# A change to a kernel

A Trainium2 kernel in raw Bass. Each change is traced through the code before it is run; then its result is given, and at the end why.

## The inputs

From the reference program:

~~~python
D_MODEL = 1024
BATCH = 1
SEQ = 512
DEPTH = 1
DEC_BATCH = 8
DEC_SEQ = 4
PAST_LEN = 1024
PAGE_SIZE = 128
GLA_HEADS = 4
GLA_DK = 64
GLA_DV = 128
GLA_GATE_RANK = 16
GLA_TAU = 16.0
GLA_CHUNK = 16
GLA_WIDTH = GLA_HEADS * GLA_DV
NSA_HEADS = 8
NSA_KV_GROUPS = 2
NSA_REP = NSA_HEADS // NSA_KV_GROUPS
NSA_DH = 64
NSA_WIDTH = NSA_HEADS * NSA_DH
KV_WIDTH = NSA_KV_GROUPS * NSA_DH
CMP_STRIDE = 16
CMP_LEN = 2 * CMP_STRIDE
SEL_BLOCK = 64
SEL_PER = SEL_BLOCK // CMP_STRIDE
SEL_TOP_N = 16
WINDOW = 512
Q_BLOCK = 64
D_FF = 2816
CONV_W = 3
RMS_EPS = 1e-6
BIG = 1e30
IN_SIZES = (GLA_HEADS * GLA_DK, GLA_HEADS * GLA_DK, GLA_WIDTH, GLA_GATE_RANK, GLA_WIDTH,
            NSA_WIDTH, KV_WIDTH, KV_WIDTH, KV_WIDTH, KV_WIDTH, KV_WIDTH, KV_WIDTH, 3 * NSA_HEADS)
D_IN = sum(IN_SIZES)
kernel_name = "hymba_gla_nsa_convffn_step"
~~~

The reference program's inputs, by name, type and shape:

~~~text
x_prompt: float32 [1, 512, 1024]
x_sample: float32 [8, 4, 1024]
cache_kv: float32 [1, 80, 128, 4, 2, 64]
cache_win: float32 [1, 8, 512, 2, 2, 64]
state_gla: float32 [1, 8, 4, 64, 128]
state_conv: float32 [1, 8, 2, 2816]
page_table: int32 [8, 8]
c_prompt: float32 [1, 1024]
c_sample: float32 [8, 1024]
norm1: float32 [1, 1024]
norm2: float32 [1, 1024]
w_ada: float32 [1, 1024, 6144]
b_ada: float32 [1, 6144]
w_in: float32 [1, 1024, 2856]
w_gla_a: float32 [1, 16, 256]
b_gla_a: float32 [1, 256]
gla_norm: float32 [1, 512]
q_norm: float32 [1, 64]
kc_norm: float32 [1, 64]
ks_norm: float32 [1, 64]
kw_norm: float32 [1, 64]
w_ck: float32 [1, 32, 64, 64]
w_cv: float32 [1, 32, 64, 64]
nsa_norm: float32 [1, 512]
w_out: float32 [1, 1024, 1024]
w_up: float32 [1, 1024, 2816]
w_gate: float32 [1, 1024, 2816]
conv_w: float32 [1, 3, 2816]
conv_b: float32 [1, 2816]
w_down: float32 [1, 2816, 1024]
~~~

## The kernel

This version passes the check below. Parts that the changes do not touch are left out, as marked.

~~~python
from contextlib import ExitStack
import numpy as np
import concourse.bass as bass
from concourse import mybir
F32 = mybir.dt.float32
I32 = mybir.dt.int32
F32R = mybir.dt.float32r
ALU = mybir.AluOpType
ACT = mybir.ActivationFunctionType
AX = mybir.AxisListType
P = 128
D = 1024
KD = D // P
SEQ = 512
NB = 8
TS = 4
NS = NB * TS
# ... lines 18 to 21 left out
QT = SEQ // P
# ... lines 23 to 40 left out
DF = 2816
FT = DF // P
EPS = 1e-6
BIG = 1e30
SEQS = 1 + NB
# ... lines 46 to 76 left out
    at, cols = 0, {}
# ... lines 78 to 126 left out
class Steps:
    def __init__(self, eng, sem):
        self.eng, self.sem, self.base, self.n, self.i, self.per = eng, sem, 0, 0, None, 0
    def mark(self, ins):
        ins.then_inc(self.sem, 1)
        self.n += 1
    def settle(self):
        at = self.base + self.n
        self.eng.wait_ge(self.sem, at if self.i is None else self.i * self.per + at)
    def link(self, ins):
        self.mark(ins)
# ... lines 138 to 143 left out
def hybrid_layer(nc, A, out, cst):
    scr_gate = nc.dram_tensor("scr_gate", (2, G * R, TS, 3, PAIRS), F32, kind="Internal").ap()
    scr_o = nc.dram_tensor("scr_o", (NB, G, R, TS, DH), F32, kind="Internal").ap()
    with ExitStack() as ctx:
        def sb(name, shape, dt=F32):
            return ctx.enter_context(nc.sbuf_tensor(name, shape, dt))
        def sem(name):
            return ctx.enter_context(nc.semaphore(name))
        ctx.enter_context(nc.allow_non_contiguous_dma(reason="small gathers of gates and scalars"))
        twin = [ctx.enter_context(nc.psum_tensor(f"bank{n}", [P, 2, 512], F32)) for n in ("01", "23", "47", "56")]
        bank = [twin[n][:, h, :] for n, h in ((0, 0), (0, 1), (1, 0), (1, 1), (2, 0), (3, 0), (3, 1), (2, 1))]
        wide = twin[3]
        span = [b[:, :, :].rearrange("p h n -> p (h n)")[:, 512 - HALF:512 - HALF + TOK] for b in twin]
        shapes = {
            "feat": [P, KD, TOK],
# ... lines 159 to 161 left out
            "qk": [P, R + 4, TOK],
# ... lines 163 to 165 left out
        with ExitStack() as scope:
            feat, ring, z, gr, qk, room, cs = [scope.enter_context(nc.sbuf_tensor(n, sh, F32)) for n, sh in shapes.items()]
        same_place = {n: sb(n + "_r", sh, F32R) for n, sh in shapes.items()}
        qT, kT = qk[:, 0:R, :], qk[:, R:R + 4, :]
# ... lines 170 to 173 left out
        mod = sb("mod", [P, 6 * KD, SEQS])
        gain = sb("gain", [P, KD, SEQS])
        cols = sb("cols", [P, 74])
        conv = sb("conv", [P, FT, 20])
# ... lines 178 to 185 left out
        def at(a, *shape, rows=P):
            n = 1
            for s in shape:
                n *= s
            v = room[0:rows, a:a + n]
            if len(shape) == 2:
                return v.rearrange("p (a b) -> p a b", b=shape[1])
            if len(shape) == 3:
                return v.rearrange("p (a b c) -> p a b c", b=shape[1], c=shape[2])
            return v
        def const(name, rows=P):
            return cs[0:rows, CC[name][0]:CC[name][1]]
        def spread(ap, n):
            return ap.unsqueeze(len(ap.shape)).to_broadcast(list(ap.shape) + [n])
        def among(ap, n):
            return ap.unsqueeze(1).to_broadcast([ap.shape[0], n] + list(ap.shape[1:]))
        def per_seq(ap):
            return ap.rearrange("p (b t) -> p b t", t=TS) if len(ap.shape) == 2 \
                else ap.rearrange("p k (b t) -> p k b t", t=TS)
# ... lines 205 to 211 stand in the diff
        silu = at(3584, H, TOK)
        arow = [at(n, 512) for n in (1408, 256, 1408, 18608)]
        qn = at(14000, TILES, G * R * DH)
        sqj = at(2560, 768)
        gqk = at(3328, 4, TOK)
        gaT = at(5504, TOK, rows=16)
        la, lt = at(6048, TILES, 256), at(7328, TILES, 256)
# ... lines 219 to 225 left out
        oTs, attS = at(8320, H, NS), at(8448, H, NS, rows=NS)
        S = at(0, 2, DV)
        att, kdT, kdsT, utmp = at(256, 2, 2, P), at(768, 2, P), at(1024, 2, P, rows=NS), at(1280, DV)
        s0 = at(16560, NB, 2, DV)
        vm = [at(6048, 4, H * DV, rows=NS), at(9696, 4, H * DV, rows=NS)]
        wga, bga = at(11264, 256, rows=16), at(11520, 256, rows=1)
# ... lines 232 to 243 left out
        sc = [z[:, n, Z_Q:Z_Q + SEQ] for n in range(4)] + [feat[:, n, 0:SEQ] for n in range(4)]
# ... lines 245 to 247 left out
        dsel, dwin = at(7168, PAST + NS, rows=PR), at(8224, WIN + NS, rows=PR)
        dpt = at(8768, 15, PR)
        kraw, dksq, dkrs, dkcn, dvT = [at(9728 + 126 * n, 2, NCS) for n in range(5)]
        dvc = at(10360, 2, P, rows=NCS)
        qbd = at(10616, 2, G, R * TS)
        pc, pg, pb = [at(10688 + 64 * n, NCS, rows=PR) for n in range(3)]
        pb = pb[:, 0:14]
        peq = at(10832, 14, rows=PR)
        drop = at(10848, NSEL, rows=PR)
        dsm = at(10864, 20, rows=PR)
        dacc = at(10888, PAIRS * P, rows=PR)
        gdec = at(13464, 3, PAIRS, rows=PR)
        act = at(0, FT, TOK)
        yT = cv = zf[:, 0:2 * TOK].rearrange("p (a b) -> p a b", a=2)
        cin = zf[:, 1088:1088 + 2 * NB * 6].rearrange("p (a b) -> p a b", a=2)
        utail = zf[:, 1184:1184 + FT * 18].rearrange("p (f c) -> p f c", c=18)
        ustage = cs[0:18, LATE:LATE + DF]
        def act_high(k):
# ... lines 266 to 269 left out
            if k < 20:
                return at(FT * TOK, 3, TOK)[:, k - 17, :]
            return cs[:, LATE + DF + (k - 20) * TOK:LATE + DF + (k - 19) * TOK]
# ... lines 273 to 275 left out
        feat_f, qk_f = feat[:, :, :].rearrange("p a b -> p (a b)"), qk[:, :, :].rearrange("p a b -> p (a b)")
        PARTS = [(0, KD), (KD, 2 * KD), (2 * KD, FT)]
# ... lines 278 to 285 left out
            c = k // KD
            low, high = down_part(s, c)
            w = slice((k - PARTS[c][0]) * P, (k - PARTS[c][0] + 1) * P)
            return low[:, w], high[:, w]
        ld_cond, ld_rows, ld_const, ld_consts, ld_x, ld_frows, ld_small = map(
            sem, ("ld_cond", "ld_rows", "ld_const", "ld_consts", "ld_x", "ld_frows", "ld_small"))
        ld_place = [sem(f"ld_place{n}") for n in range(4)]
# ... lines 293 to 299 stand in the diff
            sem, ("qsq_ok", "qss_ok", "qrs_ok", "qn_ok", "q_t", "qT_ok", "k_t", "kT_ok", "kv_ok"))
        gexp_ok, gate_ok = map(sem, ("gexp_ok", "gate_ok"))
        la_out, la_ok, lal_ok, lag_ok, b_out, dl_ok, ex_ok, glaq_ok = map(
            sem, ("la_out", "la_ok", "lal_ok", "lag_ok", "b_out", "dl_ok", "ex_ok", "glaq_ok"))
        dec_ok, keyc_ok, att_out, att_ok, o_out, o_ok = map(
            sem, ("dec_ok", "keyc_ok", "att_out", "att_ok", "o_out", "o_ok"))
        ld_s0, vm_ok, sg_out, sg_ok = map(sem, ("ld_s0", "vm_ok", "sg_out", "sg_ok"))
        gla_over, ld_wk, ld_wv = map(sem, ("gla_over", "ld_wk", "ld_wv"))
        bd_zero = [sem("bd_zero_k"), sem("bd_zero_v")]
        st, st_y = sem("st"), sem("st_y")
        st_gla, st_gate = sem("st_gla"), sem("st_gate")
        cmp_pe, cmp_dve, cmp_act = map(sem, ("cmp_pe", "cmp_dve", "cmp_act"))
        cs_out, cs_ok, ce_ok, cp_ok, cpt_out, cpt_ok = map(
            sem, ("cs_out", "cs_ok", "ce_ok", "cp_ok", "cpt_out", "cpt_ok"))
        hb_free, hb_ok, s_out, s_ok, e_ok, f_ok, t_out, ta_ok, td_ok = map(
            sem, ("hb_free", "hb_ok", "s_out", "s_ok", "e_ok", "f_ok", "t_out", "ta_ok", "td_ok"))
        pv_out, op_out, osq_ok, ov_ok, ss_out, orr_ok, mg_t, ones_ok = map(
            sem, ("pv_out", "op_out", "osq_ok", "ov_ok", "ss_out", "orr_ok", "mg_t", "ones_ok"))
        ld_k, ld_kw, v_free, passed = [sem("ld_k0"), sem("ld_k1")], sem("ld_kw"), sem("v_free"), sem("passed")
        ld_v, dt_out, dt_act, dq_ok = map(sem, ("ld_v", "dt_out", "dt_act", "dq_ok"))
        da_pe, da_dve, da_act = map(sem, ("da_pe", "da_dve", "da_act"))
        st_o, ld_o = map(sem, ("st_o", "ld_o"))
        mx_act, mx_dve, mx_t, mx_ok = map(sem, ("mx_act", "mx_dve", "mx_t", "mx_ok"))
        gs_ok, init_ok = sem("gs_ok"), sem("init_ok")
        ld_w = [sem(f"ld_w{k}") for k in range(2)]
        ld_u = [[sem(f"ld_u{k}{j}") for j in range(2)] for k in range(2)]
        ld_d = [[sem(f"ld_d{k}{c}") for c in range(3)] for k in range(2)]
        w_high_ok, w_split, u_high_ok, u_split, d_high_ok, d_split = map(
            sem, ("w_high_ok", "w_split", "u_high_ok", "u_split", "d_high_ok", "d_split"))
        fh_ok, fl_ok, ah_ok, al_ok = map(sem, ("fh_ok", "fl_ok", "ah_ok", "al_ok"))
        y_ok, res_ok, a_ok = [[sem(f"{n}_ok{k}") for k in range(2)] for n in ("y", "res", "a")]
        y_out, yt_out = map(sem, ("y_out", "yt_out"))
        u_out, cv_ok, cvd_ok, gel_ok = map(sem, ("u_out", "cv_ok", "cvd_ok", "gel_ok"))
        ut_t, ut_ok = sem("ut_t"), sem("ut_ok")
        dve_steps, act_steps = sem("dve_steps"), sem("act_steps")
# ... lines 335 to 340 left out
        def pt_home(u):
            r, br, t, g = ATT[u]
            first = pt[br][g][:, t * P:(t + 1) * P]
            return bass.AP(tensor=first.tensor, offset=first.offset, ap=[first.ap[0], [384, t + 1], [1, P]])
        DONE = []
        done_a = done_u = done_s = 0
        for n, item in enumerate(STREAM):
            mine = [u for u in UNITS if u[1] == n]
# ... lines 349 to 354 stand in the diff
            return arow[(0 if m < 4 else 2) + m % 2]
        def stream_slot(n):
            p = PLACE[n]
            return ring[:, p, :] if p < 2 else zf[:, (p - 2) * SLOT:(p - 1) * SLOT]
        def loaded(n):
            return ld_place[PLACE[n]], 16 * PLACE[:n + 1].count(PLACE[n])
        def unit_bank(n):
# ... lines 362 to 381 left out
        def _(sp):
# ... lines 383 to 386 left out
            sp.dma_start(cond[0:KD, :], A["c_prompt"].rearrange("s (k p) -> (s k) p", p=P)).then_inc(ld_cond, 16)
            sp.dma_start(cond[KD:SEQS * KD, :], A["c_sample"].rearrange("s (k p) -> (s k) p", p=P)).then_inc(ld_cond, 16)
            sp.dma_start(cs[:, 0:FIRST], cst[:, 0:FIRST]).then_inc(ld_const, 16)
            for name, first, n in (("norm1", 0, 8), ("norm2", 8, 8), ("b_ada", 16, 48), ("gla_norm", 66, 4)):
                sp.dma_start(rows[first:first + n, :],
                             A[name].rearrange("l (k p) -> (l k) p", p=P)).then_inc(ld_rows, 16)
            for name, row in (("kc_norm", 64), ("q_norm", 65)):
                for g in range(G):
                    sp.dma_start(rows[row:row + 1, g * DH:(g + 1) * DH], A[name]).then_inc(ld_rows, 16)
            nsa_rows = A["nsa_norm"].rearrange("l (g r d) -> (l r) g d", g=G, r=R)
            for g in range(G):
                sp.dma_start(rows[70:74, g * DH:(g + 1) * DH], nsa_rows[:, g, :]).then_inc(ld_rows, 16)
            w_ada = A["w_ada"].rearrange("l (k p) n -> (l p) k n", p=P)
            w_in = A["w_in"].rearrange("l (k p) n -> (l p) k n", p=P)
            for n, item in enumerate(STREAM):
                former = [m for m in range(n) if PLACE[m] == PLACE[n]]
                if former:
                    sp.wait_ge(*DONE[former[-1]])
                c0, width = (item[1] * 512, 512) if item[0] == "a" else item[1:]
                sp.dma_start(stream_slot(n)[:, 0:KD * width].rearrange("p (k n) -> p k n", k=KD),
                             (w_ada if item[0] == "a" else w_in)[:, :, c0:c0 + width]).then_inc(loaded(n)[0], 16)
# ... lines 408 to 419 stand in the diff
                    sp.dma_start(frows[19:20, :], A["conv_b"]).then_inc(ld_frows, 16)
                    sp.dma_start(wga[:, :], A["w_gla_a"][0]).then_inc(ld_small, 16)
                    sp.dma_start(bga[:, :], A["b_gla_a"]).then_inc(ld_small, 16)
                    for j, name in enumerate(("ks_norm", "kw_norm")):
                        sp.dma_start(kgain[:, j, :], A[name][0].partition_broadcast(P)).then_inc(ld_small, 16)
                    sp.dma_start(table[:, :],
                                 A["page_table"].rearrange("b n -> (b n)").unsqueeze(0)).then_inc(ld_small, 16)
                    sp.dma_start(cs[:, FIRST:CW], cst[:, FIRST:CW]).then_inc(ld_consts, 16)
            for kv, name, done, ld in ((1, "w_cv", DONE[-2], ld_wv), (0, "w_ck", DONE[-1], ld_wk)):
                sp.wait_ge(*done)
                for g in range(G):
                    sp.dma_start(wc[kv][g * DH:(g + 1) * DH, :, g * DH:(g + 1) * DH],
                                 A[name][0].rearrange("j d e -> d j e")).then_inc(ld, 16)
# ... lines 433 to 436 left out
            cache = A["cache_kv"].rearrange("l n p a g d -> (l n) p (a g d)")
            window = A["cache_win"].rearrange("l b (t p) a g d -> (l b) p t (a g d)", p=P)
            def page_numbers(i, s):
                return [sp.value_load(table[0:1, bass.ds(i * 2 * PAGES + (s * PAGES + n), 1)],
                                      min_val=0, max_val=A["cache_kv"].shape[1] - 1) for n in range(PAGES)]
# ... lines 442 to 470 left out
            w_out = A["w_out"][0]
            sp.wait_ge(da_pe, 8 * (PAIRS - 1) + 3)
            primed(sp, v_free, PAIRS)
            sp.dma_start(x[:, 0:QT, :], A["x_prompt"].rearrange("b (t p) d -> (b p) t d", p=P)).then_inc(ld_x, 16)
            sp.dma_start(x[0:NS, QT, :], A["x_sample"].rearrange("b t d -> (b t) d")).then_inc(ld_x, 16)
# ... lines 476 to 486 left out
            w_ug = [A[n][0].rearrange("(k p) n -> p k n", p=P) for n in ("w_up", "w_gate")]
            for n in range(FT):
# ... lines 489 to 492 left out
            w_down = A["w_down"][0].rearrange("(k p) n -> p k n", p=P)
            y_p, y_s = out[0].rearrange("b (t p) d -> (b p) t d", p=P), out[1].rearrange("b t d -> (b t) d")
            def load_down(n):
                for c, (k0, k1) in enumerate(PARTS):
                    if n == 0:
                        sp.wait_ge(u_out, 2 * (FT - 2) + c + 1)
                    elif n == 1:
                        sp.wait_ge(u_out, 2 * FT)
# ... lines 501 to 517 left out
                store_result(n)
            sp.wait_ge(st, 16 * 12)
            sp.wait_ge(st_y, 16 * (2 + 2 * KD))
            sp.wait_ge(st_gla, 32)
            sp.wait_ge(st_gate, 16 * NB)
            sp.wait_ge(st_o, GD + 16 * 2 * NB)
            for s in (ld_cond, ld_const, ld_consts):
                sp.wait_ge(s, 16)
# ... lines 526 to 531 stand in the diff
            pool.wait_ge(o_ok, 2 * QT)
            for b in range(NB // 2):
                pool.tensor_scalar(vm[0][:, b, :], z[0:NS, QT, 0:H * DV], const("seqmask", NS)[:, b:b + 1], None,
                                   ALU.mult).then_inc(vm_ok, 1)
            pool.wait_ge(sg_out, 2)
            for b in range(NB // 2):
                pool.tensor_scalar(vm[1][:, b, :], z[0:NS, QT, 0:H * DV],
                                   const("seqmask", NS)[:, NB // 2 + b:NB // 2 + b + 1], None,
# ... lines 540 to 589 left out
            for k in range(5, KD):
                pool.wait_ge(fh_ok, 9 + k + 1)
                pool.tensor_tensor(rounded(feat[:, k, 0:SEQ]), feat[:, k, 0:SEQ], high_part(qk[:, k, 0:SEQ]),
                                   ALU.subtract).then_inc(fl_ok, 1)
            for n in range(1, FT):
# ... lines 595 to 598 left out
                    pool.wait_ge(d_high_ok, 3 * n + c + 1)
                    pool.tensor_tensor(rounded(low), low, high_part(high), ALU.subtract).then_inc(d_split, 1)
        @block.tensor
        def _(pe):
            def flip(dst, src, n=P):
                return pe.transpose(dst, src, ident[0:n, 0:n])
            pe.wait_ge(ld_const, 16)
            pe.wait_ge(ld_rows, 16 * 10)
# ... lines 607 to 620 stand in the diff
            def ada_group(m):
                n = STREAM.index(("a", m))
                pe.wait_ge(*loaded(n))
                w = stream_slot(n)[:, 0:KD * 512].rearrange("p (k n) -> p k n", k=KD)
                if m == 4:
                    pe.wait_ge(unit_act, EARLY // 2)
                    pe.wait_ge(unit_dve, EARLY // 2)
                if m >= 2:
                    pe.wait_ge(mod_ok, m - 1)
                for k in range(KD):
                    band = slice((k % 4) * BAND, (k % 4 + 1) * BAND)
                    last = pe.matmul(ada_bank(m)[band, :], cT[:, k, :], w[:, k, :],
                                     start=(k < 4), stop=(k >= 4), skip_group_check=True)
                last.then_inc(ada_out, 1)
            def ada_flip(m):
                pe.wait_ge(ada_row, m + 1)
                for e in range(4):
                    last = pe.matmul(ada_bank(m)[:, e * SEQS:(e + 1) * SEQS], ada_rows(m)[:, e * P:(e + 1) * P],
                                     const("fold"), start=True, stop=True)
                last.then_inc(ada_t, 1)
            def unit_product(u):
# ... lines 642 to 648 left out
                if kind == "t":
                    t = dst[1]
                    for k in range(KD):
                        last = pe.matmul(b[0:ROWS[t], 0:width], feat[:, k, t * P:t * P + ROWS[t]],
                                         w[:, k, 0:width], start=(k == 0), stop=(k == KD - 1))
                else:
                    for k in range(KD):
                        last = pe.matmul(b[0:width, :], w[:, k, c0:c0 + width], feat[:, k, 0:SEQ],
                                         start=(k == 0), stop=(k == KD - 1))
# ... lines 658 to 663 stand in the diff
                                             w[:, k, c0:c0 + width], feat[:, k, SEQ:TOK],
# ... lines 665 to 683 stand in the diff
            pe.wait_ge(ld_small, 80)
            pe.wait_ge(samp_ok, 2)
            pe.wait_ge(ld_consts, 16)
            for t in range(TILES):
                dst = bank[4 + t // 2][0:ROWS[t], (t % 2) * 256:(t % 2 + 1) * 256]
                pe.matmul(dst, gaT[:, t * P:t * P + ROWS[t]], wga[:, :], start=True, stop=False)
                last = pe.matmul(dst, const("tri", 1)[:, 0:ROWS[t]], bga[:, :], start=False, stop=True)
            last.then_inc(la_out, 1)
            unit_product(EARLY)
            unit_product(EARLY + 1)
            ada_group(4)
# ... lines 695 to 704 left out
            ada_flip(4)
            ada_group(5)
            pe.wait_ge(glaq_ok, 1)
            for step in range(2 * QT):
# ... lines 709 to 715 left out
                flip(bank[4][:, 2 * P:3 * P], keyc[u][:, NCH - 1, :]).then_inc(att_out, 1)
                if step in (1, 3):
                    ada_flip(5 + step // 2)
                    ada_group(6 + step // 2)
                unit_product(EARLY + 4 + step)
                if step == 5:
                    ada_flip(7)
                    ada_group(8)
# ... lines 724 to 743 left out
            for p in range(2):
                last = flip(bank[6][0:NS, p * P:(p + 1) * P], kds[:, p, :])
# ... lines 746 to 760 left out
            for h in range(H):
                last = flip(bank[6][0:NS, h * P:(h + 1) * P], oTs[:, h, :])
# ... lines 763 to 773 left out
            for m in range(9, 12):
                ada_flip(m - 1)
                ada_group(m)
            ada_flip(11)
# ... lines 778 to 781 left out
            for r in range(R):
                for t in range(QT):
                    last = flip(bank[4 + r][:, t * P:(t + 1) * P], qn[:, t, r * P:(r + 1) * P])
                last.then_inc(q_t, 1)
            for r in range(R):
                last = flip(bank[0][:, r * NS:(r + 1) * NS], qn[0:NS, QT, r * P:(r + 1) * P], NS)
            last.then_inc(q_t, 1)
            pe.wait_ge(kv_ok, 1)
            for j, c in enumerate((Z_KC, Z_VC, Z_KS, Z_KW)):
                pe.wait_ge(qT_ok, j + 1)
                for t in range(QT):
                    last = flip(bank[4 + j][:, t * P:(t + 1) * P], z[:, t, c:c + P])
                last.then_inc(k_t, 1)
            for j, c in enumerate((Z_KS, Z_KW)):
                last = flip(bank[1][:, j * NS:(j + 1) * NS], z[0:NS, QT, c:c + P], NS)
# ... lines 797 to 799 left out
            pe.wait_ge(mod_ok, 12)
# ... lines 801 to 808 left out
            flip(bank[7][:, 0:P], vrep.rearrange("p a b -> p (a b)")).then_inc(cmp_pe, 1)
# ... lines 810 to 822 left out
            for t in range(QT):
# ... lines 824 to 829 left out
                for g in range(G):
                    last = flip(bank[4 + u][:, g * P:(g + 1) * P],
# ... lines 832 to 842 left out
            def weights(n):
                for u in (2 * n, 2 * n + 1):
# ... lines 845 to 848 left out
                    for k in range(t + 1):
                        last = flip(bank[4 + u % 2][:, k * P:(k + 1) * P], sc[u % 8][:, k * P:(k + 1) * P])
# ... lines 851 to 889 left out
            for k, n in enumerate((2, 3, 5, 6)):
                for t in range(QT):
                    last = flip(bank[n][:, t * P:(t + 1) * P], z[:, t, k * P:(k + 1) * P])
                last.then_inc(mg_t, 1)
            def piece(i, v):
# ... lines 895 to 901 left out
                for q in range(4):
                    src = kwin[:, q, :] if w == 6 else kpage[:, (w // 3) * 4 + q, (w % 3) * P:(w % 3 + 1) * P]
                    last = flip(bank[v % 2][:, q * P:(q + 1) * P], src)
                last.then_inc(dt_out, 1)
            def sample_turn(i, following):
# ... lines 907 to 932 left out
                for s in range(2):
                    last = flip(bank[3][0:NCS, s * P:(s + 1) * P], dvT[:, s, :])
# ... lines 935 to 952 left out
                for k, src in enumerate(srcs):
                    last = flip(wide[0:src.shape[-1], k // 8, (k % 8) * PR:(k % 8 + 1) * PR], src, PR)
# ... lines 955 to 973 left out
            pe.wait_ge(mx_ok, H)
# ... lines 975 to 979 left out
            for k in range(KD):
                last = flip(bank[7][:, k * NS:(k + 1) * NS], z[0:NS, QT, k * P:(k + 1) * P], NS)
            last.then_inc(mx_t, 1)
            def split_product(dst, high, low, x_high, x_low, first, last):
                pe.matmul(dst, rounded(high), rounded(x_high), start=first, stop=False)
                pe.matmul(dst, rounded(high), rounded(x_low), start=False, stop=False)
                return pe.matmul(dst, rounded(low), rounded(x_high), start=False, stop=last)
            def product(first, n, halfway):
                m, s = KD * first + n, n % 2
                if not first:
                    primed(pe, w_split, n + 1)
                behind(pe, y_ok[s], KD * first + 2 * (n // 2))
                for half in (slice(0, HALF), slice(HALF, TOK)):
                    if half.start:
                        halfway()
                    for k in range(FT if first else KD):
                        if first and n == 0 and half.start == 0:
                            pe.wait_ge(al_ok, k + 1)
                        if first and half.start == 0 and k % KD == 0:
                            pe.wait_ge(d_split, 3 * n + k // KD + 1)
                        if first:
                            (low, high), x_high, x_low = down_tile(s, k), act_high(k), act[:, k]
                        else:
                            w = slice(k * P, (k + 1) * P)
                            high, low, x_high, x_low = w_high[s][:, w], w_low[s][:, w], qk[:, k], feat[:, k]
                        last = split_product(span[s][:, half], high, low, x_high[:, half], x_low[:, half],
                                             k == 0, k == (FT if first else KD) - 1)
                last.then_inc(y_out, 1)
            def result_flips(first, n):
                s = n % 2
                pe.wait_ge(y_ok[s], KD * first + 2 * (n // 2) + 2)
                behind(pe, res_ok[s], KD * first + 2 * (n // 2))
                for t in range(QT):
                    flip(bank[4 + s][:, t * P:(t + 1) * P], yT[:, s, t * P:(t + 1) * P])
                flip(bank[6 + s][0:NS, 0:P], yT[:, s, SEQ:TOK]).then_inc(yt_out, 1)
            def tail_flips(a, b):
                for f in range(a, b):
                    if f == 4 * QT:
                        pe.wait_ge(ut_ok, 2)
                    last = flip(bank[4 + (f // 4) % 4][0:18, (f % 4) * P:(f % 4 + 1) * P], utail[:, f, :])
                    if f % 4 == 3 or f == FT - 1:
                        last.then_inc(ut_t, 1)
            pe.wait_ge(fl_ok, 9)
            for n in range(KD):
                product(0, n, lambda: result_flips(0, n - 1) if n else None)
            result_flips(0, KD - 1)
# ... lines 1026 to 1031 stand in the diff
                behind(pe, a_ok[s], n // 2)
                for j in range(2):
                    pe.wait_ge(u_split, 2 * n + j + 1)
                    for half in (slice(0, HALF), slice(HALF, TOK)):
                        for k in range(KD):
                            w = slice(k * P, (k + 1) * P)
                            last = split_product(span[2 * s + j][:, half], u_high[s][j][:, w], u_low[s][j][:, w],
                                                 qk[:, k, half], feat[:, k, half], k == 0, k == KD - 1)
                    last.then_inc(u_out, 1)
            pe.wait_ge(a_ok[0], FT // 2)
            def tails():
                pe.wait_ge(a_ok[1], FT // 2)
                pe.wait_ge(gel_ok, FT)
                tail_flips(0, 4 * QT)
            product(1, 0, tails)
            tail_flips(4 * QT, FT)
# ... lines 1048 to 1052 left out
        def _(act_eng):
            a = act_eng
            steps = Steps(a, act_steps)
            def root(dst, src, scale):
                steps.link(a.activation(dst, src, ACT.Ln, bias=eps[0:src.shape[0]], scale=scale))
                return a.activation(dst, dst, ACT.Exp, scale=-0.5)
            a.wait_ge(ld_cond, 32)
            a.activation(cexp, cond, ACT.Exp, scale=-1.0).then_inc(cexp_ok, 1)
            a.wait_ge(ld_const, 16)
            def norm_roots(turn):
                for t in range(TILES):
# ... lines 1064 to 1072 stand in the diff
                a.activation(home, unit_bank(n)[0:home.shape[0], 0:home.shape[-1]], ACT.Copy).then_inc(unit_act, 1)
            for n in range(0, EARLY, 2):
                unit_out_of_bank(n)
            a.wait_ge(la_ok, 2)
            for rows_, tiles in ((P, slice(0, QT)), (NS, slice(QT, TILES))):
                v = lt[0:rows_, tiles, :]
                steps.link(a.activation(v, la[0:rows_, tiles, :], ACT.Abs))
                steps.link(a.activation(v, v, ACT.Exp, scale=-1.0))
                a.activation(v, v, ACT.Ln, bias=1.0).then_inc(lal_ok, 1)
# ... lines 1082 to 1084 left out
            for dst, src, sign in ((qe, qe, 1.0), (qg, bT, 1.0), (kes, tail, -1.0), (kds, kds, 1.0),
                                   (ebl, bT[:, :, P - 1:SEQ:P], 1.0), (efac, efac, 1.0),
                                   (ebs, tail[:, :, TS - 1::TS], 1.0)):
                last = a.activation(dst, src, ACT.Exp, scale=sign)
            last.then_inc(ex_ok, 1)
            a.wait_ge(glaq_ok, 1)
            def decays(step):
# ... lines 1092 to 1094 left out
                for c in range(NCH):
                    n = (c + 1) * CH
                    last = a.activation(decay[u][:, c, 0:n], bT[:, p, t * P:t * P + n], ACT.Exp,
                                        bias=ref[:, p, t, c:c + 1], scale=-1.0)
# ... lines 1099 to 1121 left out
            a.activation(gates[:, 0:QT, :], z[:, 0:QT, Z_NG:ZW], ACT.Exp, scale=-1.0)
            a.activation(gates[0:NS, QT, :], z[0:NS, QT, Z_NG:ZW], ACT.Exp, scale=-1.0).then_inc(gexp_ok, 1)
            for r in range(R):
                a.wait_ge(q_t, r + 1)
                a.activation(qT[:, r, 0:SEQ], bank[4 + r][:, :], ACT.Copy, scale=qgain[:, 0:1]).then_inc(qT_ok, 1)
            a.wait_ge(q_t, R + 1)
            a.activation(qT[:, :, SEQ:TOK], bank[0][:, 0:R * NS].rearrange("p (r n) -> p r n", r=R), ACT.Copy,
                         scale=qgain[:, 0:1]).then_inc(qT_ok, 1)
            a.activation(silu, gr[:, :, :], ACT.Exp, scale=-1.0).then_inc(mx_act, 1)
# ... lines 1131 to 1145 left out
            def expo(n):
                for u in (2 * n, 2 * n + 1):
# ... lines 1148 to 1151 left out
                    a.activation(sc[u % 8][:, 0:w], sc[u % 8][:, 0:w], ACT.Exp, bias=smn[:, u % 8:u % 8 + 1],
                                 scale=-1.0, accum_out=srs[:, u % 8:u % 8 + 1]).then_inc(e_ok, 1)
# ... lines 1154 to 1166 left out
            expo(0)
            for n in range(NU // 2):
                if n + 1 < NU // 2:
                    expo(n + 1)
                transposed(n)
                if n % 8 == 2 and n >= 8:
                    out_squares(n // 8 - 1)
            out_squares(R - 1)
# ... lines 1175 to 1186 stand in the diff
                a.activation(piece_home(v // 7, v % 7), bank[v % 2][:, :], ACT.Copy).then_inc(dt_act, 1)
            def sample_turn(i, following):
                def pieces(lo, hi):
                    if following:
                        for v in range(lo, hi):
                            piece(i + 1, v)
                a.wait_ge(da_pe, i * 8 + 4)
                root(dkrs, bank[2][:, 0:2 * NCS].rearrange("p (s n) -> p s n", s=2), 1.0 / DH).then_inc(da_act, 1)
                pieces(0, 2)
                primed(a, da_dve, i * 10 + 6)
                a.activation(pc, pc, ACT.Exp, bias=dsm[:, 0:1], scale=-1.0, accum_out=dsm[:, 1:2]).then_inc(da_act, 1)
                pieces(2, 14)
                primed(a, da_dve, i * 10 + 8)
                a.activation(dsel, dsel, ACT.Exp, bias=dsm[:, 2:3], scale=-1.0, accum_out=dsm[:, 4:5])
                a.activation(dwin, dwin, ACT.Exp, bias=dsm[:, 3:4], scale=-1.0, accum_out=dsm[:, 5:6]).then_inc(da_act, 1)
# ... lines 1202 to 1223 left out
                a.wait_ge(ld_w[n % 2], 48 * (n // 2 + 1))
                behind(a, y_out, n - 1)
                a.activation(rounded(w_high[n % 2]), w_raw[n % 2], ACT.Copy).then_inc(w_high_ok, 1)
            def rounded_up(n):
                for j in range(2):
                    a.wait_ge(ld_u[n % 2][j], 16 * (n // 2 + 1))
                    a.activation(rounded(u_high[n % 2][j]), u_low[n % 2][j], ACT.Copy).then_inc(u_high_ok, 1)
            rounded_up(0)
# ... lines 1232 to 1237 stand in the diff
                up = span[2 * s]
                taps = conv[:, n, :]
                inp = cin[:, s, :].rearrange("p (b c) -> p b c", c=6)
                a.wait_ge(u_out, 2 * n + 1)
                behind(a, a_ok[s], n // 2)
                steps.mark(a.activation(inp[:, :, 2:6], per_seq(up[:, SEQ:TOK]), ACT.Copy))
                steps.mark(a.activation(inp[:, :, 0:2], taps[:, 0:16].rearrange("p (b c) -> p b c", c=2), ACT.Copy))
                a.activation(utail[:, n, 0:2], up[:, SEQ - 2:SEQ], ACT.Copy)
                a.activation(cv[:, s, :], up, ACT.Identity, bias=taps[:, 19:20],
                             scale=taps[:, 18:19]).then_inc(cv_ok, 1)
# ... lines 1248 to 1259 left out
            for n in range(FT):
                if n + 1 < FT:
# ... lines 1262 to 1266 left out
            rounded_act(FT - 1)
# ... lines 1268 to 1270 left out
        def _(v):
# ... lines 1272 to 1288 left out
            def norm_rows(turn):
                v.wait_ge(rstd_ok, turn + 1)
                for t in range(TILES):
                    m = ROWS[t]
                    v.tensor_scalar(xn[0:m, t, :], x[0:m, t, :], nss[0:m, t:t + 1], None, ALU.mult).then_inc(xn_ok, 1)
            def norm(turn):
                first = 3 * KD * turn
                v.wait_ge(mod_ok, 4 if turn == 0 else 12)
# ... lines 1297 to 1311 stand in the diff
                v.tensor_copy(ada_rows(m), ada_bank(m)[:, :]).then_inc(ada_row, 1)
            def mod_group(m):
                v.wait_ge(ada_t, m + 1)
                v.tensor_tensor(mod[:, 4 * m:4 * m + 4, :],
                                ada_bank(m)[:, 0:4 * SEQS].rearrange("p (e c) -> p e c", c=SEQS),
                                spread(cols[:, 16 + 4 * m:20 + 4 * m], SEQS), ALU.add).then_inc(mod_ok, 1)
            def unit_out_of_bank(n):
                home = unit_home(UNITS[n])
                v.wait_ge(unit_out, n + 1)
                v.tensor_copy(home, unit_bank(n)[0:home.shape[0], 0:home.shape[-1]]).then_inc(unit_dve, 1)
            ada_row_out(0)
            norm_rows(0)
            for m in range(1, 4):
                ada_row_out(m)
# ... lines 1326 to 1335 stand in the diff
                                  bank[7][:, 0:4 * NS].rearrange("p (j n) -> p j n", j=4)).then_inc(samp_ok, 1)
                if n == 9:
                    v.wait_ge(samp_out, 2)
                    v.tensor_copy(gaT[:, SEQ:TOK], bank[6][0:16, 0:NS])
                    v.tensor_copy(gr[:, :, SEQ:TOK],
                                  bank[6][:, NS:5 * NS].rearrange("p (j n) -> p j n", j=4)).then_inc(samp_ok, 1)
            v.wait_ge(la_out, 1)
# ... lines 1343 to 1509 left out
            def block_weights(t):
# ... lines 1511 to 1515 left out
                bias = const("cbias")[:, t * 256:(t + 1) * 256].rearrange("p (h n) -> p h n", n=32)
                for g in range(G):
                    last = v.tensor_tensor(s[:, g * R:(g + 1) * R, :],
                                           bank[u + 2 * g][:, 0:P].rearrange("p (h n) -> p h n", n=32),
                                           bias[:, g * R:(g + 1) * R, :], ALU.add)
# ... lines 1521 to 1565 left out
            def out_columns(r):
                v.wait_ge(pv_out, 2 * r + 2)
                v.tensor_scalar(feat[:, H + r, 0:SEQ], bank[6 + r % 2][:, :], cols[:, 70 + r:71 + r], None,
# ... lines 1569 to 1578 left out
            for k, n in enumerate((2, 3, 5, 6)):
                v.wait_ge(mg_t, k + 1)
                v.tensor_tensor(feat[:, k, 0:SEQ], bank[n][:, :], gr[:, k, 0:SEQ], ALU.mult).then_inc(mx_ok, 1)
            v.wait_ge(orr_ok, 1)
            v.wait_ge(ov_ok, R)
            for r in range(R):
                v.tensor_tensor(feat[:, H + r, 0:SEQ], feat[:, H + r, 0:SEQ], orr, ALU.mult).then_inc(mx_ok, 1)
# ... lines 1586 to 1654 left out
            def feature_rest(turn, first, tiles):
                for k in range(first, min(tiles, KD)):
                    v.wait_ge(fh_ok, 9 * turn + k + 1)
                    v.tensor_tensor(rounded(feat[:, k, 0:SEQ]), feat[:, k, 0:SEQ], high_part(qk[:, k, 0:SEQ]),
                                    ALU.subtract).then_inc(fl_ok, 1)
            def sample_rest(turn):
                v.wait_ge(fh_ok, 9 * turn + 9)
                v.tensor_tensor(rounded(feat[:, :, SEQ:TOK]), feat[:, :, SEQ:TOK], high_part(qk[:, :, SEQ:TOK]),
# ... lines 1663 to 1675 left out
            v.tensor_tensor(feat[:, 0:H, SEQ:TOK], tail[:, 0:H, :], gr[:, :, SEQ:TOK], ALU.mult).then_inc(mx_ok, 1)
            v.tensor_tensor(feat[:, H:KD, SEQ:TOK], tail[:, H:KD, :], spread(cols[:, 66 + H:66 + KD], NS),
                            ALU.mult).then_inc(mx_ok, 1)
            def residual(first):
                gate = (2 + 3 * first) * KD
                for n in range(KD):
                    s, done = n % 2, KD * first + n
                    v.wait_ge(y_out, done + 1)
                    behind(v, yt_out, done - 1)
                    m = mod[:, gate + n, :]
                    v.tensor_scalar(yT[:, s, 0:SEQ], span[s][:, 0:SEQ], m[:, 0:1], None, ALU.mult).then_inc(y_ok[s], 1)
                    v.tensor_tensor(per_seq(yT[:, s, SEQ:TOK]), per_seq(span[s][:, SEQ:TOK]),
                                    spread(m[:, 1:SEQS], TS), ALU.mult).then_inc(y_ok[s], 1)
                    v.wait_ge(yt_out, done + 1)
                    col = slice(n * P, (n + 1) * P)
                    xp = x[:, 0:QT, col]
                    v.tensor_tensor(xp, bank[4 + s][:, :].rearrange("p (t c) -> p t c", t=QT), xp,
# ... lines 1693 to 1699 stand in the diff
            norm_rows(1)
            norm(1)
            feature_rest(1, 0, 5)
            sample_rest(1)
            def act_rest(n):
                v.wait_ge(ah_ok, n + 1)
                v.tensor_tensor(rounded(act[:, n, :]), act[:, n, :], high_part(act_high(n)), ALU.subtract).then_inc(al_ok, 1)
            for n in range(FT):
                s = n % 2
                up = span[2 * s]
                taps = conv[:, n, :]
# ... lines 1711 to 1727 left out
            act_rest(FT - 1)
            for b in range(6):
                v.wait_ge(ut_t, b + 1)
                n = min(512, DF - b * 512)
                v.tensor_copy(ustage[:, b * 512:b * 512 + n], bank[4 + b % 4][0:18, 0:n]).then_inc(ut_ok, 1)
            residual(1)
_INS = ['x_prompt', 'x_sample', 'cache_kv', 'cache_win', 'state_gla', 'state_conv', 'page_table', 'c_prompt',
# ... lines 1735 to 1737 left out
_OUTS = [(1, SEQ, D), (NB, TS, D), (1, 1, SEQ, 4, G, DH), (1, NB, TS, 4, G, DH), (1, 1, WIN, 2, G, DH),
         (1, NB, WIN, 2, G, DH), (1, 1, H, DK, DV), (1, NB, H, DK, DV), (1, 1, 2, DF), (1, NB, 2, DF)]
# ... lines 1740 to 1754 left out
~~~

## The check

Each version is built for the chip and then run in the instruction-level simulator with its race detector on. The run must end, and the outputs must be finite and agree with the reference within bounds. A version can fail by a data race, a semaphore race, a deadlock, NaN or inf, wrong values, a read of memory that it has not written, or a refusal by the build. The simulator fills memory that was never written with NaN and refuses most reads of bytes that still belong to an earlier tile.

## Change 1, to the kernel above

~~~diff
--- before.py
+++ after.py
@@ -205,7 +205,7 @@
         ident, eps = const("ident"), const("eps")
         zf = z[:, :, :].rearrange("p a b -> p (a b)")
         cond, cexp = at(0, P, rows=SEQS * KD), at(1024, P, rows=SEQS * KD)
-        frows = at(2048, DF, rows=20)
+        frows = qk[0:20, :, :].rearrange("p a b -> p (a b)")[:, 0:DF]
         rows = at(9984, P, rows=74)
         xn, junk = at(4864, TILES, D), at(10112, D)
         kgain = at(13856, 2, DH)
@@ -293,7 +293,7 @@
         cols_t, cols_ok, cexp_ok, csil_ok, cT_t, cT_ok, conv_t, conv_ok = map(
             sem, ("cols_t", "cols_ok", "cexp_ok", "csil_ok", "cT_t", "cT_ok", "conv_t", "conv_ok"))
         ada_out, ada_row, ada_t, mod_ok = map(sem, ("ada_out", "ada_row", "ada_t", "mod_ok"))
-        rstd_ok, xn_ok, xn_t, feat_ok = map(sem, ("rstd_ok", "xn_ok", "xn_t", "feat_ok"))
+        rstd_ok, xn_ok, xn_t, feat_ok, fe_ok, ld_x0 = map(sem, ("rstd_ok", "xn_ok", "xn_t", "feat_ok", "fe_ok", "ld_x0"))
         unit_out, unit_act, unit_dve, samp_out, samp_ok = map(
             sem, ("unit_out", "unit_act", "unit_dve", "samp_out", "samp_ok"))
         qsq_ok, qss_ok, qrs_ok, qn_ok, q_t, qT_ok, k_t, kT_ok, kv_ok = map(
@@ -349,6 +349,10 @@
             done_a, done_u = done_a + (item[0] == "a"), done_u + len(mine)
             done_s += bool(mine) and mine[0][0] == "f"
             DONE.append((ada_out, done_a) if not mine else (samp_out, done_s) if mine[0][0] == "f" else (unit_out, done_u))
+        def norm_bank(k):
+            return bank[(0, 1, 2, 3, 7, 4, 5, 0)[k]]
+        def normed(turn, k):
+            return (fe_ok, 4 * turn + k // 2 + 1) if k % 2 else (feat_ok, 6 * turn + k // 2 + 1)
         def ada_bank(m):
             return bank[(4 if m < 4 else 2) + m % 2]
         def ada_rows(m):
@@ -408,12 +412,7 @@
                 if n == 6:
                     sp.wait_ge(xn_ok, TILES)
                     sp.dma_start(s0, A["state_gla"].rearrange("l b (p hh) d e -> (l hh d) b p e", p=2)).then_inc(ld_s0, 16)
-                if n == 1:
-                    sp.dma_start(x[:, 0:QT, :],
-                                 A["x_prompt"].rearrange("b (t p) d -> (b p) t d", p=P)).then_inc(ld_x, 16)
-                    sp.dma_start(x[0:NS, QT, :],
-                                 A["x_sample"].rearrange("b t d -> (b t) d")).then_inc(ld_x, 16)
-                if n == 3:
+                if n == 5:
                     sp.dma_start(frows[0:16, :],
                                  A["state_conv"].rearrange("l b k f -> (l b k) f")).then_inc(ld_frows, 16)
                     sp.dma_start(frows[16:19, :], A["conv_w"][0]).then_inc(ld_frows, 16)
@@ -526,6 +525,9 @@
         @block.gpsimd
         def _(pool):
             kv_p, kv_s, win_p, win_s = out[2], out[3], out[4], out[5]
+            pool.dma_start(x[:, 0:QT, :], A["x_prompt"].rearrange("b (t p) d -> (b p) t d", p=P)).then_inc(ld_x0, 16)
+            pool.dma_start(x[0:NS, QT, :], A["x_sample"].rearrange("b t d -> (b t) d")).then_inc(ld_x0, 16)
+            pool.wait_ge(feat_ok, 6)
             pool.dma_start(win_s[0, :, 0:WIN - TS].rearrange("b k a g d -> b (k a g d)"),
                            A["cache_win"][0, :, TS:WIN].rearrange("b k a g d -> b (k a g d)")).then_inc(st, 16)
             pool.wait_ge(ld_consts, 16)
@@ -607,14 +609,18 @@
             flip(bank[0][:, 0:74], rows, 74).then_inc(cols_t, 1)
             pe.wait_ge(csil_ok, 1)
             flip(bank[1][:, 0:KD * SEQS], cexp, KD * SEQS).then_inc(cT_t, 1)
+            def norm_columns(turn, first, last):
+                for k in range(first, last):
+                    if k == 5 or k == 6:
+                        pe.wait_ge(mod_ok, k - 2)
+                    if k == 7:
+                        pe.wait_ge(*normed(turn, 0))
+                    for t in range(QT):
+                        ins = flip(norm_bank(k)[:, t * P:(t + 1) * P], xn[:, t, k * P:(k + 1) * P])
+                    ins.then_inc(xn_t, 1)
             def norm_transposes(turn):
                 pe.wait_ge(xn_ok, TILES * (turn + 1))
-                for k in range(KD):
-                    if k >= 4:
-                        pe.wait_ge(feat_ok, 10 * turn + k - 3)
-                    for t in range(QT):
-                        last = flip(bank[k % 4][:, t * P:(t + 1) * P], xn[:, t, k * P:(k + 1) * P])
-                    last.then_inc(xn_t, 1)
+                norm_columns(turn, 0, 5)
                 for k in range(KD):
                     last = flip(bank[6][:, k * NS:(k + 1) * NS], xn[0:NS, QT, k * P:(k + 1) * P], NS)
                 last.then_inc(xn_t, 1)
@@ -658,6 +664,7 @@
                 last.then_inc(unit_out, 1)
                 if kind == "f" and UNITS[u + 1][1] != n:
                     pe.wait_ge(conv_ok, 1)
+                    pe.wait_ge(feat_ok, 6)
                     for j, (_, _, _, c0, width) in enumerate([m for m in UNITS if m[1] == n]):
                         for k in range(KD):
                             last = pe.matmul((bank[7] if item[1] == 0 else bank[6])[0:width, j * NS:(j + 1) * NS],
@@ -665,19 +672,24 @@
                                              start=(k == 0), stop=(k == KD - 1))
                     last.then_inc(samp_out, 1)
             pe.wait_ge(cT_ok, 1)
-            for m in range(4):
+            ada_group(0)
+            ada_group(1)
+            ada_flip(0)
+            norm_transposes(0)
+            for m in (2, 3):
                 ada_group(m)
-                if m:
-                    ada_flip(m - 1)
+                ada_flip(m - 1)
             ada_flip(3)
-            norm_transposes(0)
-            pe.wait_ge(ld_frows, 48)
-            for f in range(FT):
-                last = flip(bank[7][:, f * 20:(f + 1) * 20], frows[:, f * P:(f + 1) * P], 20)
-            last.then_inc(conv_t, 1)
-            pe.wait_ge(feat_ok, 10)
+            norm_columns(0, 5, KD)
+            for k in range(KD):
+                pe.wait_ge(*normed(0, k))
             for u in range(EARLY):
                 unit_product(u)
+                if u == 2:
+                    pe.wait_ge(ld_frows, 48)
+                    for f in range(FT):
+                        last = flip(bank[7][:, f * 20:(f + 1) * 20], frows[:, f * P:(f + 1) * P], 20)
+                    last.then_inc(conv_t, 1)
             pe.wait_ge(unit_act, EARLY // 2)
             pe.wait_ge(unit_dve, EARLY // 2)
             pe.wait_ge(mod_ok, 4)
@@ -1026,6 +1038,7 @@
             pe.wait_ge(res_ok[0], KD)
             pe.wait_ge(res_ok[1], KD)
             norm_transposes(1)
+            norm_columns(1, 5, KD)
             pe.wait_ge(fl_ok, 18)
             for n in range(FT):
                 s = n % 2
@@ -1064,9 +1077,17 @@
                     m = ROWS[t]
                     steps.link(a.activation(junk[0:m], x[0:m, t, :], ACT.Square, accum_out=nss[0:m, t:t + 1]))
                 root(nss[:, :], nss[:, :], 1.0 / D).then_inc(rstd_ok, 1)
-            a.wait_ge(ld_x, 32)
+            def norm(turn):
+                first = 3 * KD * turn
+                a.wait_ge(feat_ok, 6 * turn + 1)
+                for k in range(1, KD, 2):
+                    a.wait_ge(xn_t, 9 * turn + k + 1 + (k > 4))
+                    a.activation(feat[:, k, 0:SEQ], norm_bank(k)[:, :], ACT.Identity, bias=mod[:, first + k, 0:1],
+                                 scale=gain[:, k, 0:1]).then_inc(fe_ok, 1)
+            a.wait_ge(ld_x0, 32)
             a.wait_ge(init_ok, 1)
             norm_roots(0)
+            norm(0)
             def unit_out_of_bank(n):
                 home = unit_home(UNITS[n])
                 a.wait_ge(unit_out, n + 1)
@@ -1175,12 +1196,11 @@
             a.wait_ge(ss_out, 1)
             root(orr, bank[4][:, :], 1.0 / (G * R * DH)).then_inc(orr_ok, 1)
             def rounded_features(turn, first, last):
-                ready, n = ((mx_ok, 0), (feat_ok, 10))[turn]
                 for k in range(first, min(last, KD)):
-                    a.wait_ge(ready, n + k + 1)
+                    a.wait_ge(*(normed(1, k) if turn else (mx_ok, k + 1)))
                     a.activation(rounded(qk[:, k, 0:SEQ]), feat[:, k, 0:SEQ], ACT.Copy).then_inc(fh_ok, 1)
                 if last > KD:
-                    a.wait_ge(ready, n + KD + 2)
+                    a.wait_ge(*((feat_ok, 12) if turn else (mx_ok, KD + 2)))
                     a.activation(rounded(qk[:, :, SEQ:TOK]), feat[:, :, SEQ:TOK], ACT.Copy).then_inc(fh_ok, 1)
             def piece(i, v):
                 primed(a, dt_out, i * 14 + (v + 8))
@@ -1232,6 +1252,7 @@
             a.wait_ge(res_ok[0], KD)
             a.wait_ge(res_ok[1], KD)
             norm_roots(1)
+            norm(1)
             rounded_features(1, 0, KD + 1)
             def convolution(n):
                 s = n % 2
@@ -1297,15 +1318,15 @@
                 link(v.scalar_tensor_tensor(out=gain[:, :, :], in0=mod[:, first + KD:first + 2 * KD, :], scalar=1.0,
                                             in1=spread(cols[:, KD * turn:KD * (turn + 1)], SEQS),
                                             op0=ALU.add, op1=ALU.mult))
-                for k in range(KD):
-                    v.wait_ge(xn_t, 9 * turn + k + 1)
-                    v.tensor_scalar(feat[:, k, 0:SEQ], bank[k % 4][:, :], gain[:, k, 0:1], mod[:, first + k, 0:1],
+                for k in range(0, KD, 2):
+                    v.wait_ge(xn_t, 9 * turn + k + 1 + (k > 4))
+                    v.tensor_scalar(feat[:, k, 0:SEQ], norm_bank(k)[:, :], gain[:, k, 0:1], mod[:, first + k, 0:1],
                                     ALU.mult, ALU.add).then_inc(feat_ok, 1)
-                v.wait_ge(xn_t, 9 * turn + 9)
+                v.wait_ge(xn_t, 9 * turn + 6)
                 src = bank[6][:, 0:KD * NS].rearrange("p (k b t) -> p k b t", k=KD, t=TS)
                 dst = per_seq(feat[:, :, SEQ:TOK])
                 v.tensor_tensor(dst, src, spread(gain[:, :, 1:SEQS], TS), ALU.mult).then_inc(feat_ok, 1)
-                v.wait_ge(feat_ok, 10 * turn + 9)
+                v.wait_ge(feat_ok, 6 * turn + 5)
                 v.tensor_tensor(dst, dst, spread(mod[:, first:first + KD, 1:SEQS], TS), ALU.add).then_inc(feat_ok, 1)
             def ada_row_out(m):
                 v.wait_ge(ada_out, m + 1)
@@ -1326,10 +1347,11 @@
                 mod_group(m - 1)
             mod_group(3)
             norm(0)
-            v.wait_ge(conv_t, 1)
-            v.tensor_copy(conv[:, :, :], bank[7][:, 0:FT * 20].rearrange("p (f c) -> p f c", c=20)).then_inc(conv_ok, 1)
             for n in range(1, EARLY, 2):
                 unit_out_of_bank(n)
+                if n == 1:
+                    v.wait_ge(conv_t, 1)
+                    v.tensor_copy(conv[:, :, :], bank[7][:, 0:FT * 20].rearrange("p (f c) -> p f c", c=20)).then_inc(conv_ok, 1)
                 if n == 3:
                     v.wait_ge(samp_out, 1)
                     v.tensor_copy(gqk[:, :, SEQ:TOK],
@@ -1693,7 +1715,7 @@
                                     ALU.add).then_inc(res_ok[s], 1)
                     xs = x[0:NS, QT, col]
                     v.tensor_tensor(xs, bank[6 + s][0:NS, 0:P], xs, ALU.add).then_inc(res_ok[s], 1)
-            v.wait_ge(ld_x, 64)
+            v.wait_ge(ld_x, 32)
             v.wait_ge(st, 16 * 12)
             sample_rest(0)
             residual(0)
~~~

### Trace

1. Hunks in order.
- `frows` moves from room columns 2048.. to `qk[0:20]`, flattened, 2816 columns.
- New semaphores `fe_ok` and `ld_x0`.
- New helpers `norm_bank` (banks 0,1,2,3,7,4,5,0) and `normed`.
- SP drops the first x load, and its small loads move from `n == 3` to `n == 5`.
- Pool loads x onto `ld_x0`, then waits `feat_ok` 6 before its first store.
- PE gets `norm_columns`. In `norm_transposes`, five columns and then the samples go through bank 6.
- `unit_product` waits `feat_ok` 6 before sample products.
- PE start is reordered; conv flips come after unit 2.
- PE turn 1 adds `norm_columns(1, 5, KD)`.
- ACT gets `norm` for odd k, at both turns, and waits `ld_x0`.
- `rounded_features` waits through `normed`.
- DVE `norm` handles even k and the samples; its conv copy comes after unit 1.
- DVE's late x wait goes from 64 to 32.

2. `frows` size and bytes. `qk` is `[P, R + 4, TOK]`. `qT` takes R planes of the 8, so R is 4, and TOK is 512+32=544: 4352 columns, and 2816 fit. The DMAs write rows 0–15, 16–18 and 19, and the flip reads 20 rows, so every byte read is written. The count is 3×16=48, matching `pe.wait_ge(ld_frows, 48)`. Why move it? `gqk = at(3328, 4, TOK)` lies inside the old range 2048–4863, and units 0–2 are now evacuated before the conv flips, so the old place would have collided. The printed writers of `qk` (`qT` after `q_t`, the rounded features) come long after the flips. Some views are left out, so an earlier unseen user of `qk` cannot be excluded.

3. x load. Pool issues two DMAs, 32 in all, and ACT waits `ld_x0` 32 before `norm_roots(0)`; only the full total is used, so sharing is safe. DVE `norm_rows` reads x behind `rstd_ok`. The later SP loads put 32 on `ld_x`, and `v.wait_ge(ld_x, 32)` matches. Pool's `feat_ok` 6 comes from DVE's turn-0 norm, which needs x but no later Pool instruction visible here. The init lines for `init_ok` are left out.

4. Early PE order against DVE. PE: group 0, group 1, flip 0 (`ada_row` 1), then `xn_ok` 5. DVE: `ada_row_out(0)`, then `norm_rows(0)`, then row 1, mod 0, row 2, mod 1, row 3, mod 2, mod 3. Flip 0 is met by row 0; the xn wait is met by `norm_rows`, which needs only ACT's `rstd_ok`. Group 2 waits `mod_ok` 1: DVE row 1 needs `ada_out` 2, already given, and mod 0 needs `ada_t` 1, given. Flip 1 needs row 2 in count, done. Group 3 waits `mod_ok` 2: row 2 needs group 2, mod 1 needs flip 1, both past. Flips 2 and 3 follow. No cycle.

5. Does ACT block this chain? It sits in `a.wait_ge(feat_ok, 1)` after `norm_roots(0)`. The mod chain uses PE and DVE only, and cexp was issued earlier. DVE reaches `norm(0)` with `mod_ok` 4 without ACT, so ACT is released.

6. xn_t counts. k=0..4 give 1..5, samples 6, k=5,6,7 give 7,8,9. DVE even waits: 1,3,5 and, for k=6, 6+1+1=8. ACT odd waits: 2,4,7,9. Sample wait 6. All agree. feat_ok: evens 1..4, sample multiply 5, add 6; the self-wait is 5. `normed(0, 6)`=feat_ok 4, `normed(0, 7)`=fe_ok 4. In turn 1: evens 7..10, samples 11 and 12, fe_ok 5..8; the sample rounding waits 12. They agree.

7. Bank reuse, turn 0. Banks 4 and 5 hold ada groups 0–3. Column 5 writes bank 4 after `mod_ok` 3, the mod_group(2) read; column 6 writes bank 5 after `mod_ok` 4. Column 7 writes bank 0 after feat_ok 1, the DVE read of column 0. That DVE read needs `xn_t` 1 only, so column 7 cannot wait on itself.

8. Bank 0 also held the `cols` transpose, and group 2's `mod_ok` wait no longer precedes the first norm flip. Is the cols read finished? Its copy is among left-out lines; DVE's opening block is left out and precedes `norm_rows`. If the copy sits there, PE's `xn_ok` wait covers it, the Trainium skill giving VectorE a strict FIFO queue. Bank 1's read is covered by `pe.wait_ge(cT_ok, 1)`.

9. Do ACT and DVE meet in one bank? At turn 0 DVE takes banks 0, 2, 7, 5 and 6; ACT takes 1, 3, 4 and, for k=7, bank 0. Bank 0 is rewritten after DVE's read, and ACT waits `xn_t` 9. The Trainium skill makes even read against read in one bank and quadrant an error; here none coincide.

10. ACT operand order. ACT reads `gain` and `mod`, both written by DVE. `feat_ok` 1 belongs to the DVE instruction that consumed gain after `link`, so the write is complete. Identity with bias and scale columns is the form `convolution` already uses; PSUM read and SBUF write are legal. In turn 1 gain is rewritten after `xn_ok` and residual work that lies behind PE's wait on all `fe_ok`, so the turn-0 reads are over.

11. Units. PE waits `normed(0, k)` for all eight columns, releasing banks 0–5 and 7, but not bank 6, whose sample read may still run. `unit_bank` is left out; samples of item 1 use bank 6 after `feat_ok` 6. The feat sample columns are read by the sample products behind that wait; a "t" unit with t=QT before the first "f" group would not be covered. The first "f" group has four units (`gqk` takes four slices of bank 7), and DVE expects `samp_out` 1 after unit 3, which fits units 0–3 being first.

12. Conv at u == 2: could it lock? Conv flips write bank 7, whose column 4 was read (`normed(0, 4)`). The sample product of the first group falls at u=3 or later because four units are needed, so `conv_ok` is waited after conv_t is issued. DVE waits conv_t after unit 1; unit 2's evacuation is ACT's, and unit 3's possible dependence on unit 1 is met before the wait. SP must reach n == 5: with four places its former is an earlier stream item. STREAM and PLACE are left out, but places holding ada groups are released by PE before units begin. PE waits `ld_small` and `ld_consts` only after the EARLY units; `fold` was already used without `ld_consts`.

13. xn lifetime. xn covers 4864–9983, and `gaT` at 5504 is written by a unit. All units follow the `normed` waits, so the last transposes are done. `junk` and `rows` lie above 9984; `wga` at 11264 lies beyond junk's end 11136.

14. Turn 1. PE waits res_ok of both halves, 8 each (4 results × 2), so banks 4–7 are read out; banks 0–3 were read before y_ok. ACT overwrites odd feat columns after feat_ok 7, itself behind `xn_t` 10, thus behind the products reading feat. Column 7 waits feat_ok 7. Spans are then rewritten after `fl_ok` 18, which needs all rounded features and so all bank reads. `feature_rest` and Pool still wait 9 per turn on `fh_ok`.

15. Forecast. Visible counts, banks and wait order all close. The riskiest new access is column 7 into bank 0, closed by `pe.wait_ge(*normed(turn, 0))`; the remaining doubt is bank 6 in early units and unseen early uses of `qk`. A pass is expected, with a data race as the main alternative.

Verdict before the run: it passes the check (chance of passing: 81 in 100).

### Result

The version passed the check. It also gave the right result on a Trainium2 chip.

## Why change 1 passed

A near version failed with a data race:

~~~text
RaceCondition: Single-core race (core 0)
WRITE(room) without proper synchronization with prior op WRITE(room) that updates ld_frows to 16, but this WRITE only waited on ld_frows >= 0. The prior op is SDMA packets on HWDGE queue of SP (qSPDynamicHW) engines 0,1,2,3,4,5,6,7,8,9,10,11,12,13,14,15 (#19 on engine 0).
Prior Instruction I-77 :  SP DMACopy out=[dt.float32@room_set+2048:[[19120, 16], [1, 2816]]] in=[dt.float32@in_state_conv_dram_set:[[2816, 16], [1, 2816]]] queue=qSPDynamicHW mode=Copy oob_is_err=True cce_op=AluOpType.bypass single_packet=False ant_dge_precooked=True  update:S[ld_frows]+=16
[cut]
~~~

From that version to this one (the hunks that bear on the fault; 4 others are left out):

~~~diff
--- before.py
+++ after.py
@@ -206,5 +206,5 @@
         zf = z[:, :, :].rearrange("p a b -> p (a b)")
         cond, cexp = at(0, P, rows=SEQS * KD), at(1024, P, rows=SEQS * KD)
-        frows = at(2048, DF, rows=20)
+        frows = qk[0:20, :, :].rearrange("p a b -> p (a b)")[:, 0:DF]
         rows = at(9984, P, rows=74)
         xn, junk = at(4864, TILES, D), at(10112, D)
~~~

The easiest place to break was the conv-row staging. Before the change, `pe.wait_ge(ld_frows, 48)` stood ahead of every unit, so `frows` in room could not meet the units' results. The change loads those rows at `if n == 5:` and flips them after unit 2. `gqk = at(3328, 4, TOK)` covers 3328–5503, and the old `frows = at(2048, DF, rows=20)` covered 2048–4863, so 3328–4863 was shared with no wait between the load and the first unit copies.

The line that holds is `frows = qk[0:20, :, :].rearrange("p a b -> p (a b)")[:, 0:DF]`. The near version kept the room address. Its message names `room_set+2048`, the `state_conv` load and a write that "only waited on ld_frows >= 0". The second instruction is cut off; a unit's copy into `gqk` is likely. The rule, that a write overlapping an earlier SP DMA's write needs an ordering wait, comes from the message.

In `qk`, the printed later writer `qT` follows `q_t`, which PE signals after the conv flips. Four other hunks between the two versions are not printed, so their part cannot be judged here; the printed part of the message names only the room write.

The norm split holds by `pe.wait_ge(*normed(turn, 0))` for bank 0 and by the matching `xn_t` counts 1–9.

The trace in hindsight. Step 2 decided it, finding the reason for the move. Two phrases in it are false. "lies inside the old range 2048–4863": `gqk` is 4×544 = 2176 columns, 3328–5503, and only its first 1536 lie there. "units 0–2 are now evacuated before the conv flips": PE only issues unit 2's product first; no printed line puts ACT's copy of it before the flips.

Step 11, "samples of item 1 use bank 6", is false: the test is `item[1] == 0`, the item's start column, and nonzero goes to bank 6.

Steps 2, 8, 11 and 12 rested on left-out lines (early `qk` users, the `cols` copy, `unit_bank`, STREAM and PLACE). The simulator pass settles those doubts for the checker; the chip run shows a right result, not the absence of races.

To carry over. When a load and its consuming wait move later past other work, compare the staging buffer's full column range with every view written in the newly opened interval, and check what orders those writes with the load itself.
